# A change to a kernel

A Trainium2 kernel in raw Bass. Each change is traced through the code before it is run; then its result is given, and at the end why.

## The inputs

From the reference program:

~~~python
D_MODEL = 1024
BATCH = 1
SEQ = 512
DEPTH = 1
MEM_LEN = 256
POOL_WINDOWS = (2, 4, 8, 16)
POOL_GROUPS = 4
POOL_GROUP_DIM = D_MODEL // 8
POOL_DIM = POOL_GROUPS * POOL_GROUP_DIM
MLA_HEADS = 8
QK_NOPE_DIM = 128
QK_ROPE_DIM = 64
V_HEAD_DIM = 128
Q_LORA_RANK = 384
KV_LORA_RANK = 256
MLA_V_DIM = MLA_HEADS * V_HEAD_DIM
ROPE_THETA = 10000.0
Q_BLOCK = 128
XATTN_HEADS = 4
XATTN_HEAD_DIM = 128
XATTN_DIM = XATTN_HEADS * XATTN_HEAD_DIM
N_BRANCHES = 3
IN_SPLIT_SIZES = (POOL_DIM, Q_LORA_RANK, KV_LORA_RANK, QK_ROPE_DIM, XATTN_DIM, N_BRANCHES * D_MODEL)
D_IN = sum(IN_SPLIT_SIZES)
N_GROUPS = 4
EXPERTS_PER_GROUP = 8
N_EXPERTS = N_GROUPS * EXPERTS_PER_GROUP
TOP_K = 2
D_EXPERT = D_MODEL // 4
MOE_BLOCK = 128
RMS_EPS = 1e-6
NEG_INF = -1e30
DEPTH_2 = 2
HEAD_DIM = 64
A_Q_HEADS = 8
A_KV_HEADS = 2
WINDOW = 128
B_HEADS = 8
WIN_ROWS = 8
WIN_COLS = 16
QCOLS = 16
KCOLS = QCOLS + WIN_COLS
C_Q_HEADS = 8
C_KV_HEADS = 2
A_Q = A_Q_HEADS * HEAD_DIM
BRANCH_WIDTH = A_Q
def setup_inputs(seed=0):
    out = dict(first_inputs(seed))
    for name, value in second_inputs(seed + 1).items():
        if name != "x":
            out[name + "_2"] = value
    return out
def setup_inputs(seed=0):
    import zlib
    import numpy as np
    out = dict(_drawn_inputs(seed))
    spreads = {}
    factors = {'gate_b': 3.481,
     'q_norm_g': 3.494,
     'mem_norm_g': 3.924,
     'b_router_group': 5.914,
     'b_router_expert': 4.364,
     'ffn1_norm_2': 4.73,
     'mix_norm_2': 8.0,
     'sink_a_2': 8.0,
     'rpb_b_2': 6.037,
     'qnorm_c_2': 8.0,
     'knorm_c_2': 8.0,
     'ffn2_norm_2': 4.974,
     'final_norm_2': 2.728}
    for name, (base, spread) in spreads.items():
        noise = np.random.default_rng([zlib.crc32(name.encode()), seed]).standard_normal(out[name].shape)
        drawn = base * np.exp(spread * noise) if base else spread * noise
        out[name] = __import__('jax').numpy.asarray(drawn.astype(out[name].dtype))
    for name, factor in factors.items():
        out[name] = (out[name] * factor).astype(out[name].dtype)
    return out
~~~

## The kernel

This version passes the check below. Parts that the changes do not touch are left out, as marked.

~~~python
import math
from contextlib import ExitStack, contextmanager
import numpy as np
import concourse.bass as bass
from concourse import mybir
F32 = mybir.dt.float32
F32R = mybir.dt.float32r
I32 = mybir.dt.int32
ALU = mybir.AluOpType
ACT = mybir.ActivationFunctionType
AX = mybir.AxisListType
P = 128
D = 1024
DC = D // P
SEQ = 512
META = 16
L = SEQ + META
MEM = 256
HALF = L // 2
BANK = 512
N_ACC = 4
# ... lines 22 to 25 left out
PANEL = 8
# ... lines 27 to 29 left out
GATE, UP, DOWN = "gate", "up", "down"
# ... lines 31 to 38 left out
BLOCK = QUAD * P
EXIT_BANKS = (0, 2, 1, 3)
EXIT_CHUNKS = [2 * _b + _c for _b in EXIT_BANKS for _c in range(2)]
# ... lines 42 to 55 left out
EXPERTS = 32
N_GROUPS = 4
PER_GROUP = 8
# ... lines 59 to 63 left out
HID = 13
# ... lines 65 to 101 left out
    def next(self, name, k=1):
        self.n[name] = self.n.get(name, 0) + k
        return self.now(name)
# ... lines 105 to 109 left out
    def acc(self, b=None):
        if b is None:
            b, self.turn = self.turn, (self.turn + 1) % N_ACC
        return b, self.next(("acc", b))
    @contextmanager
    def loop(self, eng, times, first=0, **per):
        per = {(("acc", int(k[3:])) if k.startswith("acc") else k): v for k, v in per.items()}
        assert per["panel"] % 2 == 0, "a loop's body takes panels from both slots alike"
        before = dict(self.n)
# ... lines 119 to 145 left out
CAP = 64
OVERFLOW = 16
# ... lines 148 to 153 stand in the diff
PARTS = 3
class Step:
    def __init__(self, M, scores, lo, hi, turns, values, scale, mode="plain", table=None, head=None,
                 opens=False, closes=False, to=None, sink=None):
        self.M, self.scores, self.lo, self.hi, self.turns, self.values = M, scores, lo, hi, turns, values
        self.scale, self.mode, self.table, self.head = scale, mode, table, head
        self.opens, self.closes, self.to, self.sink = opens, closes, to, sink
# ... lines 161 to 164 left out
PRODUCTS = [Product(EDGE, True, 1, ("pool", 1)), Product(V_BANK, True, 0, ("pool", 2)), Product(EDGE, False, 2, ("dve", 1)),
# ... lines 166 to 176 left out
        self.table, self.sink, self.opens, self.closes, self.to, self.late = table, sink, opens, closes, to, late
class Shape:
    def __init__(self, wide, slots, stride, tiles, scale):
        self.wide, self.slots, self.stride, self.tiles, self.scale = wide, slots, stride, tiles, scale
# ... lines 181 to 191 left out
def build(nc, mem, x, meta, positions, tables, g1, g2, tab, w8, wp, wexp, y, rows_in, rows_out):
    ctx = ExitStack()
    def sb(name, shape, dt=F32):
        return ctx.enter_context(nc.sbuf_tensor(name, shape, dt))
    def sem(name):
        return ctx.enter_context(nc.semaphore(name))
    with ctx:
        X = sb("X", [P, DC, L])
        at = nc.sbuf_base
        h_hi = sb("h_hi", [P, DC, L], F32R)
        e_h_hi = nc.alloc_sbuf_tensor_at("e_h_hi", [P, 2 * W_COLS], F32, offset=at)
        at = nc.sbuf_base
        h_lo = sb("h_lo", [P, DC, L], F32R)
        e_h_lo = nc.alloc_sbuf_tensor_at("e_h_lo", [P, 2 * W_COLS], F32, offset=at)
        at = nc.sbuf_base
        fast_hi = sb("fast_hi", [P, QUAD, 7 * HALF], F32R)
        hid_hi = nc.alloc_sbuf_tensor_at("hid_hi", [P, HID, L], F32R, offset=at)
        e_hid_hi = nc.alloc_sbuf_tensor_at("e_hid_hi", [P, PARTS * W_COLS], F32, offset=at)
        tail_hi = nc.alloc_sbuf_tensor_at("tail_hi", [P, 7 * HALF], F32R, offset=at + 4 * DC * L)
        at = nc.sbuf_base
        fast_lo = sb("fast_lo", [P, QUAD, 7 * HALF], F32R)
        hid_lo = nc.alloc_sbuf_tensor_at("hid_lo", [P, HID, L], F32R, offset=at)
        e_hid_lo = nc.alloc_sbuf_tensor_at("e_hid_lo", [P, HID * L], F32, offset=at)
        tail_lo = nc.alloc_sbuf_tensor_at("tail_lo", [P, 7 * HALF], F32R, offset=at + 4 * DC * L)
        at = nc.sbuf_base
        merged = sb("merged", [P, DC, L])
        k2_hi_c = nc.alloc_sbuf_tensor_at("k2_hi_c", [P, 3 * HALF], F32R, offset=at + 4 * L)
        k2_lo_c = nc.alloc_sbuf_tensor_at("k2_lo_c", [P, 3 * HALF], F32R, offset=at + 4 * (L + 3 * HALF))
        k2_hi_a = nc.alloc_sbuf_tensor_at("k2_hi_a", [P, 2 * HALF], F32R, offset=at + 4 * (L + 6 * HALF))
# ... lines 221 to 226 stand in the diff
        w_hi = sb("w_hi", [P, 2, PANEL * P], F32R)
        e_w_hi = nc.alloc_sbuf_tensor_at("e_w_hi", [P, W_COLS], F32, offset=at)
        at = nc.sbuf_base
        w_lo = sb("w_lo", [P, 2, PANEL * P], F32R)
        e_w_lo = nc.alloc_sbuf_tensor_at("e_w_lo", [P, W_COLS], F32, offset=at)
# ... lines 232 to 237 stand in the diff
        kb = kv[:, 0:2 * L].rearrange("p (a c) -> p a c", a=2)
        vb = kv[:, 2 * L:].rearrange("p (a b c) -> p a b c", a=2, b=5)
        at = nc.sbuf_base
        s_all = sb("s_all", [P, 4 * BANK])
        sixth_hi = nc.alloc_sbuf_tensor_at("sixth_hi", [P, BLOCK], F32R, offset=at + 4 * 2 * L)
        s_sb = s_all[:, 0:3 * 5 * P].rearrange("p (a c) -> p a c", c=5 * P)
        slots = s_all[:, 0:(AHEAD + 1) * BANK].rearrange("p (a c) -> p a c", c=BANK)
        at = nc.sbuf_base
# ... lines 246 to 251 stand in the diff
        back_lo = nc.alloc_sbuf_tensor_at("back_lo", [P, 3 * BLOCK], F32R, offset=at)
        cs = sb("cs", [P, 2, L])
        at = nc.sbuf_base
        aux = sb("aux", [P, 2, 864])
        front_lo = nc.alloc_sbuf_tensor_at("front_lo", [P, 3 * BLOCK], F32R, offset=at)
        at_column = nc.alloc_sbuf_tensor_at("at_column", [P, 8, P], F32R, offset=at)
        at = nc.sbuf_base
        fourth_hi = sb("fourth_hi", [P, BLOCK], F32R)
        o_x_cols = nc.alloc_sbuf_tensor_at("o_x_cols", [P, 2 * BLOCK], F32, offset=at)
# ... lines 261 to 263 left out
        p1 = sb("p1", [P, N_G1])
        p2 = sb("p2", [P, N_G2])
        weigh = sb("weigh", [P, 2 * 2 + 2 * 2 + 3 * 2])
        sinks = sb("sinks", [P, 8 + 2 + 2])
        stat = sb("stat", [P, 2, AHEAD + 1])
# ... lines 269 to 274 stand in the diff
        ident, ones, pairs = table("ident"), table("ones"), table("pairs")
        route_at = COLUMNS["rising"][0]
        n_route = COLUMNS["before"][0] + P - route_at
        def route_table(name):
            at = COLUMNS[name][0] - route_at
            return masks[:, at:at + COLUMNS[name][1]]
# ... lines 281 to 301 left out
        acc_full = [sem(f"acc_full{i}") for i in range(N_ACC)]
        acc_free = [sem(f"acc_free{i}") for i in range(N_ACC)]
# ... lines 304 to 313 left out
        exp_done = sem("exp_done")
# ... lines 315 to 335 left out
        weighed = sem("weighed")
# ... lines 337 to 361 left out
        x_hi = sem("x_hi")
        root_inverse = sem("root_inverse")
# ... lines 364 to 369 stand in the diff
        rows_sent = sem("rows_sent")
        e_in = [[sem(f"e_in{i}_{j}") for j in range(2 * PARTS)] for i in range(2)]
# ... lines 372 to 377 left out
        last_in = [sem(f"last_in{i}") for i in range(2 * PARTS)]
        x_row_in = [sem(f"x_row_in{i}") for i in range(2)]
        x_turned = sem("x_turned")
        x_ready = sem("x_ready")
        up_used = sem("up_used")
# ... lines 383 to 386 left out
        down_used = sem("down_used")
        y_row = sem("y_row")
        y_row_out = [sem(f"y_row_out{i}") for i in range(2)]
        picked_in = [sem(f"picked_in{i}") for i in range(4)]
        summed = sem("summed")
        y_ready = sem("y_ready")
        y_out = sem("y_out")
        def acc(b, n):
            return ps[:, 2 * b:2 * b + 2, 0:HALF] if n == L else ps[:, 2 * b, 0:n]
        def as_acc(ap, n):
            return ap.rearrange("p (a c) -> p a c", a=2) if n == L else ap
        def acc_flat(b):
            return ps[:, 2 * b:2 * b + 2, :].rearrange("p a c -> p (a c)")
# ... lines 400 to 403 left out
        def grouped_pairs(kind, meta=True):
# ... lines 405 to 407 left out
            for j in range(4):
                for i in range(4):
# ... lines 410 to 418 left out
                    pairs.append(Pair(
# ... lines 420 to 424 left out
                        late=j == 3, turns=turns))
# ... lines 426 to 515 left out
        def stretch(tile, at, n=E_COLS):
            dims = tile[:, :, :] if len(tile.shape) == 3 else tile[:, :, :, :]
            flat_ = dims.rearrange("p a b -> p (a b)") if len(tile.shape) == 3 else dims.rearrange("p a b c -> p (a b c)")
            return flat_[:, at:at + n]
        e_w = [[[tile[:, W_COLS * i:W_COLS * (i + 1)] for i in range(PARTS)] for tile in (e_hid_hi, e_hid_lo)],
               [[stretch(merged, 0, W_COLS), stretch(merged, W_COLS, W_COLS), e_h_hi[:, 0:W_COLS]],
                [e_h_lo[:, 0:W_COLS], e_h_lo[:, W_COLS:2 * W_COLS], e_h_hi[:, W_COLS:2 * W_COLS]]]]
# ... lines 523 to 528 stand in the diff
        indices = flat(cs[:, :, :]).bitcast(I32)
        row_index, weight_index = indices[:, 0:2 * STEPS], indices[:, 2 * STEPS:2 * STEPS + PARTS * OVERFLOW]
        past = p_all[:, 512:512 + 8 * (STEPS + 1)].rearrange("p (a n) -> p a n", a=8)
        in_step = p_all[:, 768:768 + 8 * STEPS].rearrange("p (a n) -> p a n", a=8)
        e_act = [t32[:, i, 0:2 * P] for i in range(2)]
        a_cols = [t32[:, 2, 2 * P * i:2 * P * (i + 1)] for i in range(2)]
        o_act, o_cols = (t32[:, i, 2 * P:4 * P] for i in range(2))
        def exit_parts(tile, t):
            if t < 3:
                return [tile]
            return [tile.rearrange("p (h o c) -> p o h c", h=2, o=2)[:, o] for o in range(2)]
        def place(n):
            return 3 * (n // 2) + n % 2
        def o_place(m):
            return 3 * m + 2
        def o_weights(m, e, i):
            return e_w[0][e][i] if m == LAST_O else o_w[(PARTS * m + i) % 2][e]
# ... lines 546 to 588 left out
        def v_halves(m, first=False):
# ... lines 590 to 620 left out
        def _(pe):
# ... lines 622 to 628 left out
            def take(b=None):
                b, k = T.acc(b)
                pe.wait_ge(acc_free[b], k)
                return b
# ... lines 633 to 834 left out
            def out_proj(n):
                ready = (merged_ready, T.now("merged"))
                T.next("merged", DC)
                second = operand[0] is hid_hi
# ... lines 839 to 930 left out
            ins.then_inc(acc_full[b], 1)
            for t in range(4):
# ... lines 933 to 935 left out
                ins.then_inc(acc_full[t], 1)
            pe.wait_ge(counts_ready, 1)
# ... lines 938 to 943 left out
            ins.then_inc(acc_full[b], 1)
            b = take()
            for a in range(8):
                if a % 4 == 0:
# ... lines 948 to 953 stand in the diff
                    pe.wait_ge(x_ready, s)
                for c in range(DC):
                    ins = pe.transpose(acc_flat(0)[:, P * c:P * (c + 1)], x_rows[s % 2][:, P * c:P * (c + 1)], ident)
                ins.then_inc(x_turned, 1)
# ... lines 958 to 964 left out
            def down_rows(a_at, weights, bank=4):
                for f in range(2):
                    for half in range(2):
                        for e in range(2):
                            at = E_COLS * f + BANK * half
                            ins = pe.matmul(ps[CAP * e:CAP * (e + 1), bank + half, :], a_at[:, P * f + CAP * e:P * f + CAP * (e + 1)],
                                            weights[e][:, at:at + BANK], start=f == 0, stop=f == 1)
                return ins
# ... lines 973 to 976 left out
            def gate_up(n, i):
                if i == 0:
                    pe.wait_ge(x_ready, place(n) + 1)
                    if n > 1:
                        pe.wait_ge(a_done, n - 1)
                for e in range(2):
                    pe.wait_ge(e_in[n % 2][PARTS * e + i], 16 * (n // 2) + 16)
                up_half(2 + n % 2, i, x_cols[n % 2], [e_w[n % 2][e][i] for e in range(2)]).then_inc(up_used, 1)
            def turn(n):
# ... lines 986 to 988 left out
                elif n:
# ... lines 990 to 1001 stand in the diff
                    if m:
# ... lines 1003 to 1005 left out
                up_half(7, i, x_cols[2], [o_weights(m, e, i) for e in range(2)]).then_inc(o_used, 1)
            def o_turn(m):
                pe.wait_ge(o_done, m + 1)
                pe.wait_ge(a_ready, 2 * m + 2)
# ... lines 1010 to 1022 stand in the diff
                pe.wait_ge(acc_free[b], T.n[("acc", b)] + 1)
            turn_x(0)
            for m in range(OVERFLOW // 2):
# ... lines 1026 to 1050 left out
                if n + 3 < BASE_STEPS:
                    turn_x(place(n + 3))
                down(n + 1)
            o_turn(m)
# ... lines 1055 to 1068 stand in the diff
                pe.wait_ge(squares, 2 * DC + at + 1)
                sq = last_squares(c)
# ... lines 1071 to 1074 left out
            ins.then_inc(acc_full[b], 1)
            pe.wait_ge(joint_ready, 1)
            b = take(2)
            pe.matmul(ps[:, 2 * b, :], ones, joint_sum, start=True, stop=True).then_inc(acc_full[b], 1)
            def unit_pair(number, n, first, behind):
# ... lines 1080 to 1083 left out
                late = kind == DOWN and j == 0
# ... lines 1085 to 1087 left out
                def begun(i):
# ... lines 1089 to 1113 left out
                    by, count = PRODUCTS[i].low
# ... lines 1115 to 1130 left out
                def part(i, k, weights, low, opening=False, last=False):
# ... lines 1132 to 1238 left out
        def _(act):
# ... lines 1240 to 1244 left out
            def full(b=None):
                b, k = T.acc(b)
                act.wait_ge(acc_full[b], k)
                return b, k
# ... lines 1249 to 1266 left out
            def attention(steps, kind, base=0):
                def exps(t):
# ... lines 1269 to 1274 left out
                    if s.mode == "plain":
                        act.activation(out, score_bank(t)[0:s.M, s.lo:s.hi], ACT.Exp, bias=top,
                                       scale=s.scale, accum_out=total).then_inc(acc_free[b], 1)
# ... lines 1278 to 1300 left out
            def paired_attention(pairs, shape):
                base, turned = T.now("p_max"), T.now("p_turned")
                def exp(t, h):
# ... lines 1304 to 1415 left out
                    T.acc()
                attention(mla_steps(), "mla", g)
# ... lines 1418 to 1423 stand in the diff
            merge(SEQ, False, 0)
            act.activation(stat[:, 0, 0:1], table("eps"), ACT.Sqrt)
            for d in range(DC):
# ... lines 1427 to 1432 left out
                act.activation(h_hi[:, d, 0:SEQ], t32[:, 2 * (d % 2), 0:SEQ], ACT.Copy).then_inc(normed_hi, 1)
            b, k = full()
            T.next("panel")
            act.activation(logits_turned, ps[0:N_GROUPS + EXPERTS, 2 * b, :], ACT.Copy).then_inc(acc_free[b], 1)
            b, k = full()
            act.activation(token_root, ps[:, 2 * b, 0:4], ACT.Sqrt, bias=table("eps"), scale=1.0 / D).then_inc(acc_free[b], 1)
            T.acc()
            act.wait_ge(root_inverse, 1)
            for t in range(4):
                full(t)
                act.activation(h_rows[t], acc_flat(t), ACT.Copy, scale=token_root[:, t:t + 1]).then_inc(acc_free[t], 1)
                act.drain().then_inc(h_rows_ready, 1)
            act.wait_ge(max_ready, T.next("max"))
            z = t32[:, 0, 0:4 * (N_GROUPS + PER_GROUP)]
            act.activation(z, z, ACT.Exp).then_inc(exp_done, 1)
# ... lines 1448 to 1458 stand in the diff
                    act.wait_ge(a_turned, n - 1)
                act.activation(e_act[n % 2], ps[:, 2 + n % 2, 0:2 * P], ACT.Silu).then_inc(silu_done, 1)
            def o_silu_of(m):
                act.wait_ge(o_used, 2 * m + 2)
                if m:
                    act.wait_ge(o_turned, m)
                act.activation(o_act, ps[:, 7, 0:2 * P], ACT.Silu).then_inc(o_silu, 1)
            for m in range(OVERFLOW // 2):
                n = 2 * m
                if m:
                    o_silu_of(m - 1)
                silu_of(n)
                if m:
# ... lines 1472 to 1487 stand in the diff
            def pair_high(number, i):
# ... lines 1489 to 1495 left out
                act.activation(hi_at(number, i), src, ACT.Copy).then_inc(pair_hi, 1)
            def edge_copied(number, m):
# ... lines 1498 to 1500 left out
                act.activation(ps[:, W_BANK, 0:m], ps[:, bank_of(number, EDGE), 0:m], ACT.Copy).then_inc(w_begun, 1)
# ... lines 1502 to 1531 left out
            def operand_begun(step, d, gain, n, v):
# ... lines 1533 to 1537 left out
                act.activation(flat(v[:, 6:8, :] if high else v[:, 1:3, :]), x, ACT.Copy,
                               scale=gain[0][:, gain[1] + c:gain[1] + c + 1]).then_inc(v_scaled, 1)
# ... lines 1540 to 1543 left out
            def projected_chunk(step, d, gain, n):
                b, count = full(d % 2)
# ... lines 1546 to 1557 left out
            def ffn(step, n=L, chunk=None, load_layer=None):
# ... lines 1559 to 1571 left out
                for i, (kind, g, j) in enumerate(PLAN):
# ... lines 1573 to 1576 left out
                    late = before == UP and kind == DOWN
# ... lines 1578 to 1770 left out
        def _(ve):
            T = Tally()
            def full(b=None):
                b, k = T.acc(b)
                ve.wait_ge(acc_full[b], k)
                return b, k
            def skip(b=None):
                return T.acc(b)
            def settle():
                ve.drain()
# ... lines 1781 to 1999 left out
            def merge(n, deep, first, into, at=0, opens=False, between=()):
                by = at
                behind = list(between)
                def quarter(i):
# ... lines 2004 to 2011 left out
                    def up(d, g):
# ... lines 2013 to 2024 left out
                        tmp = t32[:, 2, 0:n]
# ... lines 2026 to 2028 left out
                        tmp = t32[:, 2:3, 0:n]
                        ve.tensor_tensor(merged[at], merged[at], tmp, ALU.add).then_inc(gate_used, 1)
                        if into:
                            settle()
                            hi, lo = (hid_hi, hid_lo) if first else (h_hi, h_lo)
# ... lines 2034 to 2066 left out
            def route():
                per, width = 4, N_GROUPS + PER_GROUP
                def wide4(ap, n):
                    return ap.unsqueeze(2).to_broadcast([P, per, n])
# ... lines 2071 to 2075 left out
                D = s_sb[:, 1, 0:per * EXPERTS]
                both = s_sb[:, 1, 128:128 + 2 * per * EXPERTS]
# ... lines 2078 to 2083 left out
                index = s_sb[:, 2, 256:256 + 2 * STEPS]
                w_rows = s_sb[:, 2, 320:320 + PARTS * OVERFLOW].rearrange("p (j q) -> p j q", q=PARTS)
                one_g, one_1, one_2, e_sel, tmp, others = (
                    s_sb[:, 0, 64 * i:64 * i + per * PER_GROUP].rearrange("p (t n) -> p t n", t=per) for i in range(6))
                one_g = one_g[:, :, 0:N_GROUPS]
                m_g, m_e, m_2, m, s_g, s_e, p_1, p_2, s_12 = (s_sb[:, 0, 400 + 4 * i:404 + 4 * i] for i in range(9))
                def tt(out, a, b, op):
                    ve.tensor_tensor(out, a, b, op)
                    settle()
                def reduce(out, a, op):
                    ve.tensor_reduce(out, a, AX.X, op)
                    settle()
# ... lines 2096 to 2126 left out
                for slot, one in enumerate((one_1, one_2)):
                    at = picks[:, per * EXPERTS * slot:per * EXPERTS * (slot + 1)]\
                        .rearrange("p (t j e) -> p t j e", t=per, j=N_GROUPS)
                    ve.tensor_tensor(at, one.unsqueeze(2).to_broadcast([P, per, N_GROUPS, PER_GROUP]), of_group, ALU.mult)
                ve.tensor_tensor(z[:, :, 0:N_GROUPS], g, wide4(m_g, N_GROUPS), ALU.subtract)
                settle()
                ve.memset(t32[:, 2, per * EXPERTS:(per + 1) * EXPERTS], 0.0)
                ve.tensor_tensor(t32[:, 2, 0:per * EXPERTS], picks[:, 0:per * EXPERTS], picks[:, per * EXPERTS:], ALU.add)\
# ... lines 2135 to 2140 stand in the diff
                ranks = ps[:, 2 * b, 0:per * EXPERTS]
                count = ps[:, 2 * b, per * EXPERTS:(per + 1) * EXPERTS]
                blocks = [P, EXPERTS, SEQ // CAP - 1]
                ve.scalar_tensor_tensor(more_than, count.unsqueeze(2).to_broadcast(blocks), 1.0 / CAP,
# ... lines 2145 to 2164 left out
                def in_steps(ap, n):
                    return ap.unsqueeze(2).to_broadcast([P, 2 * per, n])
# ... lines 2167 to 2176 left out
                for slot in range(2):
# ... lines 2178 to 2180 left out
                    ve.drain().then_inc(counts_ready, 1)
# ... lines 2182 to 2184 left out
                ve.tensor_scalar(index, ps[:, 2 * b, 0:2 * STEPS], NONE, None, ALU.add).then_inc(acc_free[b], 1)
                settle()
                ve.tensor_copy(row_index, index).then_inc(rows_ready, 1)
                reduce(owner, at_most, ALU.add)
                ve.tensor_scalar(owner, owner, float(PARTS * P), None, ALU.mult)
                settle()
# ... lines 2191 to 2213 stand in the diff
                    ve.tensor_tensor(h_lo[:, c, 0:n], t32[:, 2 * (c % 2), 0:n], h_hi[:, c, 0:n].bitcast(F32),
                                     ALU.subtract).then_inc(h_ready, 1)
# ... lines 2216 to 2230 left out
            ve.memset(weigh[:, :], 1.0)
            ve.memset(q_root[:, :], 1.0)
# ... lines 2233 to 2238 stand in the diff
                    ve.wait_ge(normed_hi, uses[c])
                    ve.tensor_tensor(lo(c), t32[:, 2 * (c % 2), 0:n], hi(c).bitcast(F32), ALU.subtract).then_inc(h_ready, 1)
# ... lines 2241 to 2377 left out
            def h_low(d):
                ve.wait_ge(normed_hi, uses[d])
                ve.tensor_tensor(h_lo[:, d, 0:SEQ], t32[:, 2 * (d % 2), 0:SEQ], h_hi[:, d, 0:SEQ].bitcast(F32),
                                 ALU.subtract).then_inc(h_ready, 1)
            for d in range(DC):
# ... lines 2383 to 2385 left out
                else:
                    ve.drain().then_inc(moe_go, 1)
# ... lines 2388 to 2390 left out
                if d < DC - 1:
                    add_square(SEQ, X[:, d:d + 1, META:L])
                h_low(d)
# ... lines 2394 to 2400 stand in the diff
                ve.tensor_tensor(x_cols[to].rearrange("p (c n) -> p c n", n=P), acc_flat(0).rearrange("p (c n) -> p c n", n=P),
                                 gains, ALU.mult).then_inc(x_ready, 1)
# ... lines 2403 to 2405 left out
            def take_a(n):
                ve.wait_ge(a_turned, n + 1)
                ve.tensor_copy(a_cols[n % 2], ps[:, 6, 0:2 * P]).then_inc(a_ready, 1)
            def o_multiply(m):
                ve.wait_ge(o_silu, m + 1)
                ve.tensor_tensor(o_act, ps[:, 7, 2 * P:4 * P], o_act, ALU.mult).then_inc(o_done, 1)
            def take_o(m):
# ... lines 2413 to 2419 stand in the diff
                    o_multiply(m - 1)
                else:
# ... lines 2422 to 2432 left out
                if m == LAST_O:
                    o_multiply(m)
                take_a(n + 1)
# ... lines 2436 to 2452 stand in the diff
                        ve.wait_ge(pair_in[number % 2], 16 * (1 + number % 2) * (number // 2 + 1))
                        first = pair_raw(number, 0)
# ... lines 2455 to 2457 left out
                    ve.tensor_tensor(s_bank(number, S3), first, pair_raw(number, 1), ALU.subtract).then_inc(s_three, 1)
                elif i == S2 and not opening(number):
                    settle()
                    ve.tensor_tensor(s_bank(number, S2), pair_raw(number, RAW[A22]), s_bank(number, S3), ALU.subtract).then_inc(s_two, 1)
                elif i == S2:
                    ve.wait_ge(s_one, number + 1)
                    ve.tensor_tensor(s_bank(number, S2), s_one_at(number), pair_raw(number, 0), ALU.subtract).then_inc(s_two, 1)
                else:
                    settle()
                    ve.tensor_tensor(s_bank(number, S4), pair_raw(number, 2), s_bank(number, S2), ALU.subtract).then_inc(s_four, 1)
# ... lines 2468 to 2541 left out
            def ffn(step, n, ended):
# ... lines 2543 to 2553 left out
                for i, (kind, g, j) in enumerate(PLAN):
# ... lines 2555 to 2557 left out
                    late = before == UP and kind == DOWN
# ... lines 2559 to 2636 left out
            def mixer(n, at, number):
# ... lines 2638 to 2644 left out
                for kind in "abc":
                    if kind == "b":
                        with T.loop(ve, 2, **(PAIRED_LOOP if meta else CLOSING_LOOP)) as g:
                            for c in range(2):
# ... lines 2649 to 2676 left out
                                def chunk(to, c=c, g=g):
                                    cols, count = (slice(0, META), META) if to == "meta" else (slice(META, L), BANK)
# ... lines 2679 to 2823 left out
            b, count = full(0)
# ... lines 2825 to 2842 left out
            def invert_final(half):
                ve.wait_ge(acc_free[final_root[0]], final_root[1] + 1)
                part = last_root[:, SEQ // 2 * half:SEQ // 2 * (half + 1)]
# ... lines 2846 to 2862 left out
        def _(pool):
# ... lines 2864 to 2929 left out
            def w_gather(m, i):
# ... lines 2931 to 2936 left out
                for e in range(2):
                    at = PARTS * (2 * m + e) + i
                    pool.indirect_dma_start(o_weights(m, e, i), None, w_table, bass.IndirectOffsetOnAxis(weight_index[:, at:at + 1], 0),
                                            bounds_check=EXPERTS * PARTS * P - 1, oob_is_err=False).then_inc(o_loaded(m, e, i)[0], 16)
            def y_scatter(s, step):
                pool.wait_ge(y_row, s + 1)
                pool.indirect_dma_start(rows_out, bass.IndirectOffsetOnAxis(row_index[:, step:step + 1], 0), y_rows[s % 2], None,
                                        bounds_check=2 * SEQ - 1, oob_is_err=False).then_inc(y_row_out[s % 2], 16)
            pool.wait_ge(rows_sent, 16 * 4)
            pool.wait_ge(rows_ready, 1)
            x_gather(place(0), 0)
            x_gather(place(1), 1)
            pool.wait_ge(rows_ready, 2)
            w_gather(0, 0)
# ... lines 2951 to 2956 stand in the diff
                    w_gather(m, 0)
                if n + 3 < BASE_STEPS:
                    x_gather(place(n + 3), n + 3)
# ... lines 2960 to 2966 left out
                y_scatter(place(n), n)
                if m < LAST_O:
# ... lines 2969 to 2976 stand in the diff
            pair_lows(0, (A12, A22))
            for step in range(2 * LAYERS):
# ... lines 2979 to 3009 left out
        def _(sp):
# ... lines 3011 to 3044 left out
            def e_load(n, i):
                if n > 1:
                    sp.wait_ge(*e_used(n - 2, i))
                for e in range(2):
                    sp.dma_start(e_w[n % 2][e][i], wexp[PARTS * (2 * n + e) + i, :, :]).then_inc(e_in[n % 2][PARTS * e + i], 16)
            sp.wait_ge(moe_go, 1)
            e_load(0, 0)
            e_load(0, 1)
            for t in range(4):
                sp.wait_ge(h_rows_ready, t + 1)
                sp.dma_start(rows_in[P * t:P * (t + 1), :], h_rows[t]).then_inc(rows_sent, 16)
            e_load(0, 2)
            e_load(1, 0)
            sp.wait_ge(x_row_in[0], 16)
            e_load(1, 1)
            e_load(1, 2)
# ... lines 3061 to 3068 stand in the diff
                    sp.dma_start(picked[slot][t], rows_out[at:at + P, :]).then_inc(picked_in[t], 16)
            sp.wait_ge(summed, 5)
            load_pair(0)
            sp.wait_ge(picked_used, 1)
            load_pair(1)
            for step in range(2 * LAYERS):
                number = PAIRS * step
                for i, (kind, g, j) in enumerate(PLAN):
# ... lines 3077 to 3079 left out
                    if step % 2 == 0 and kind == DOWN and g == len(GROUPS) - 1 and j == 1:
                        sp.wait_ge(hid_ready, 3 * UNIT_PAIRS * (step + 1))
# ... lines 3082 to 3100 left out
    at = 0
# ... lines 3102 to 3110 left out
        at, n = COLUMNS[name]
# ... lines 3112 to 3130 left out
    put("count", np.tile(np.arange(P), (P, 1)))
# ... lines 3132 to 3136 left out
    after = np.where(p[None, :] <= p[:, None], 0, NEG)
    put("causal", np.concatenate([np.zeros((P, SEQ - P)), after], axis=1))
    before = np.where(p[None, :] >= p[:, None], 0, NEG)
# ... lines 3140 to 3158 left out
    def cols(w, n, k_chunks, width=P):
# ... lines 3160 to 3221 left out
        def two_heads(at, j, within=np.arange(64)):
# ... lines 3223 to 3225 left out
        at = {"a": 0, "b": 768, "c": 2304}
# ... lines 3227 to 3246 left out
def expert_panels(a):
    out = []
    for e in range(EXPERTS):
        both = np.concatenate([a["w_gate_e"][0][e], a["w_up_e"][0][e]], axis=1)
# ... lines 3251 to 3268 left out
        at = np.where(seen, (2 * WIN_COLS - 1) * (key_row - row + 7) + off, 15 * (2 * WIN_COLS - 1))
        at = np.broadcast_to(at, (8, WIN_COLS, 8, KEY_COLS)).reshape(P, BLOCK_KEYS)
# ... lines 3271 to 3295 left out
def kernel(**inputs):
# ... lines 3297 to 3304 left out
    rows_out = nc.dram_tensor("rows_out", (2 * SEQ, D), F32).ap()
# ... lines 3306 to 3309 left out
~~~

## The check

Each version is built for the chip and then run in the instruction-level simulator with its race detector on. The run must end, and the outputs must be finite and agree with the reference within bounds. A version can fail by a data race, a semaphore race, a deadlock, NaN or inf, wrong values, a read of memory that it has not written, or a refusal by the build. The simulator fills memory that was never written with NaN and refuses most reads of bytes that still belong to an earlier tile.

## Change 1, to the kernel above

~~~diff
--- before.py
+++ after.py
@@ -148,6 +148,8 @@
 STEPS = (EXPERTS + OVERFLOW) // 2
 BASE_STEPS = EXPERTS // 2
 LAST_O = OVERFLOW // 2 - 1
+LATE_STEPS = (BASE_STEPS - 1, STEPS - 1)
+LATE_BANKS = (2, 6)
 NONE = 1024.0
 E_COLS = PANEL * P
 W_COLS = 2 * E_COLS
@@ -221,6 +223,7 @@
         at = nc.sbuf_base
         raw = sb("raw", [P, 2, PANEL * P])
         staged = nc.alloc_sbuf_tensor_at("staged", [P, 8 * HALF], F32, offset=at)
+        late_raw = nc.alloc_sbuf_tensor_at("late_raw", [P, 2, 1024], F32R, offset=at)
         k3_hi = nc.alloc_sbuf_tensor_at("k3_hi", [P, 7 * HALF], F32R, offset=at + 4 * 8 * HALF)
         k3_lo = nc.alloc_sbuf_tensor_at("k3_lo", [P, 7 * HALF], F32R, offset=at + 4 * 15 * HALF)
         at = nc.sbuf_base
@@ -232,6 +235,8 @@
         qb = sb("qb", [P, 4, L])
         at = nc.sbuf_base
         kv = sb("kv", [P, 2 * L + 2 * 5 * P])
+        late_kb = nc.alloc_sbuf_tensor_at("late_kb", [P, 1024], F32R, offset=at)
+        late_vb = nc.alloc_sbuf_tensor_at("late_vb", [P, 1024], F32R, offset=at + 4 * 2 * L)
         third_hi = nc.alloc_sbuf_tensor_at("third_hi", [P, BLOCK], F32R, offset=at + 4 * L)
         fifth_hi = nc.alloc_sbuf_tensor_at("fifth_hi", [P, BLOCK], F32R, offset=at + 4 * (2 * L + GRID_W))
         k2_lo_a = nc.alloc_sbuf_tensor_at("k2_lo_a", [P, 2 * HALF], F32R, offset=at + 4 * (2 * L + GRID_W + BLOCK))
@@ -246,6 +251,7 @@
         p_all = sb("p_all", [P, 2 * 2 * 3 * P])
         front_hi = nc.alloc_sbuf_tensor_at("front_hi", [P, 3 * BLOCK], F32R, offset=at)
         at_step = nc.alloc_sbuf_tensor_at("at_step", [P, 8, 2 * STEPS], F32R, offset=at + 4 * 1024)
+        late_split = nc.alloc_sbuf_tensor_at("late_split", [P, 8, 4], F32R, offset=at + 4 * (1024 + 8 * 2 * STEPS))
         pT = p_all[:, 0:2 * 5 * P].rearrange("p (a b c) -> p a b c", a=2, b=5)
         at = nc.sbuf_base
         t32 = sb("t32", [P, 3, L])
@@ -269,6 +275,7 @@
         share = sb("share", [P, 2 * 4])
         q_root = sb("q_root", [P, 2 * 17])
         nought = sb("nought", [P, 1])
+        late_share = sb("late_share", [P, 2])
         ps = ctx.enter_context(nc.psum_tensor("ps", [P, 2 * N_ACC, BANK], F32))
         def table(name):
             return const[:, COLUMNS[name][0]:COLUMNS[name][0] + COLUMNS[name][1]]
@@ -364,6 +371,11 @@
         route_in = sem("route_in")
         moe_go = sem("moe_go")
         o_cleared = sem("o_cleared")
+        blank_ready = sem("blank_ready")
+        blanked = sem("blanked")
+        late_share_ready = sem("late_share_ready")
+        late_hi_done = sem("late_hi_done")
+        late_lo_done = sem("late_lo_done")
         counts_ready = sem("counts_ready")
         rows_ready = sem("rows_ready")
         h_rows_ready = sem("h_rows_ready")
@@ -523,6 +535,9 @@
         o_w = [[e_w_hi[:, 0:W_COLS], e_w_lo[:, 0:W_COLS]], [flat(raw[:, :, :]), s_all[:, 0:W_COLS]]]
         x_rows = [stretch(qb, 0), stretch(qb, E_COLS)]
         y_rows = [stretch(kb, 0), stretch(vb, 0)]
+        late_hi = [late_kb[:, :], late_raw[:, 0, :]]
+        late_lo = [late_vb[:, :], late_raw[:, 1, :]]
+        late_at = [stretch(hid_hi, PARTS * W_COLS, SEQ), stretch(hid_lo, PARTS * W_COLS, SEQ)]
         h_rows = x_rows + y_rows
         x_cols = [stretch(aux, 0), p_all[:, 0:E_COLS], o_x_cols[:, :]]
         picked = [[stretch(merged, E_COLS * i) for i in range(4)], x_rows + x_cols[0:2]]
@@ -948,6 +963,11 @@
                     pe.wait_ge(counts_ready, 2 + a // 4)
                 ins = pe.matmul(ps[:, 2 * b, 0:2 * STEPS], at_column[:, a, :], at_step[:, a, :], start=a == 0, stop=a == 7)
             ins.then_inc(acc_full[b], 1)
+            pe.wait_ge(counts_ready, 4)
+            b = take()
+            for a in range(8):
+                ins = pe.matmul(ps[:, 2 * b, 0:4], at_column[:, a, :], late_split[:, a, :], start=a == 0, stop=a == 7)
+            ins.then_inc(acc_full[b], 1)
             def turn_x(s):
                 pe.wait_ge(x_row_in[s % 2], 16 * (s // 2) + 16)
                 if s:
@@ -990,12 +1010,13 @@
                     pe.wait_ge(o_ready, n // 2)
                 turn_a(e_act[n % 2]).then_inc(a_turned, 1)
             def down(n):
+                late = n == BASE_STEPS - 1
                 pe.wait_ge(a_ready, n + 1)
-                if n:
+                if n and not late:
                     pe.wait_ge(y_row, place(n))
                 for e in range(2):
                     pe.wait_ge(e_in[n % 2][PARTS * e + 2], 16 * (n // 2) + 16)
-                down_rows(a_cols[n % 2], [e_w[n % 2][e][2] for e in range(2)]).then_inc(down_used, 1)
+                down_rows(a_cols[n % 2], [e_w[n % 2][e][2] for e in range(2)], LATE_BANKS[0] if late else 4).then_inc(down_used, 1)
             def o_gate_up(m, i):
                 if i == 0:
                     pe.wait_ge(x_ready, o_place(m) + 1)
@@ -1010,13 +1031,11 @@
                 turn_a(o_act).then_inc(o_turned, 1)
             def o_down(m):
                 pe.wait_ge(o_ready, m + 1)
-                if m == LAST_O:
-                    pe.wait_ge(x_ready, STEPS)
-                else:
+                if m < LAST_O:
                     pe.wait_ge(y_row, o_place(m))
                 for e in range(2):
                     pe.wait_ge(*o_loaded(m, e, 2))
-                down_rows(o_cols, [o_weights(m, e, 2) for e in range(2)], 0 if m == LAST_O else 4).then_inc(down_used, 1)
+                down_rows(o_cols, [o_weights(m, e, 2) for e in range(2)], LATE_BANKS[1] if m == LAST_O else 4).then_inc(down_used, 1)
             for b in range(N_ACC):
                 pe.wait_ge(acc_free[b], T.n[("acc", b)] + 1)
             for b in range(N_ACC):
@@ -1055,14 +1074,29 @@
             o_down(m)
             for b in range(N_ACC):
                 take(b)
-            for t in range(4):
-                for half in range(2):
-                    if t == 3 or half == 0:
-                        pe.wait_ge(summed, t + half + 1)
-                    for c in EXIT_CHUNKS[4 * half:4 * half + 4]:
-                        ins = pe.transpose(ps[:, c, P * t:P * (t + 1)], picked[0][t][:, P * c:P * (c + 1)], ident)
-                        if t == 3 and c % 2:
-                            ins.then_inc(acc_full[c // 2], 1)
+            pe.wait_ge(y_row, STEPS - 2)
+            pe.wait_ge(x_ready, STEPS)
+            def turn_picked(t, half):
+                pe.wait_ge(summed, t + 1 + (half if t == 3 else 0))
+                for c in EXIT_CHUNKS[4 * half:4 * half + 4]:
+                    pe.transpose(ps[:, c, P * t:P * (t + 1)], picked[0][t][:, P * c:P * (c + 1)], ident)
+            def late_rows(c):
+                for late, (hi, lo) in enumerate(zip(late_hi, late_lo)):
+                    for part in (hi, lo):
+                        ins = pe.matmul(ps[:, c, :], part[:, P * c:P * (c + 1)], late_at[late], start=False, stop=late == 1 and part is lo,
+                                        skip_group_check=True)
+                return ins
+            for t in range(3):
+                turn_picked(t, 0)
+            pe.wait_ge(late_lo_done, 4)
+            for t in range(3):
+                turn_picked(t, 1)
+            for half in range(2):
+                turn_picked(3, half)
+                for c in EXIT_CHUNKS[4 * half:4 * half + 4]:
+                    ins = late_rows(c)
+                    if c % 2:
+                        ins.then_inc(acc_full[c // 2], 1)
             b = take(0)
             upper = slice(P // 2, P)
             for at, c in enumerate(EXIT_CHUNKS):
@@ -1418,6 +1452,9 @@
             several(4)
             merge(SEQ, True, 1)
             act.dma_start(masks[:, 0:n_route], tables[:, route_at:route_at + n_route]).then_inc(route_in, 16)
+            act.wait_ge(blank_ready, 1)
+            for t in range(8):
+                act.dma_start(rows_out[P * t:P * (t + 1), :], o_x_cols[:, :]).then_inc(blanked, 16)
             for g in range(3):
                 T.acc()
             last_of_panel()
@@ -1448,11 +1485,24 @@
             T.next("exp")
             T.acc()
             T.acc()
+            T.acc()
             def keep_rows(s):
                 act.wait_ge(down_used, s + 1)
                 if s > 1:
                     act.wait_ge(y_row_out[s % 2], 16 * (s // 2))
-                act.activation(y_rows[s % 2], acc_flat(0 if s == STEPS - 1 else 2), ACT.Copy).then_inc(y_row, 1)
+                act.activation(y_rows[s % 2], acc_flat(2), ACT.Copy).then_inc(y_row, 1)
+            def late_high(late):
+                act.wait_ge(down_used, STEPS - 1 + late)
+                if late == 0:
+                    act.wait_ge(late_share_ready, 1)
+                    act.wait_ge(y_row_out[0], 16 * (STEPS // 2 - 1))
+                for half in range(2):
+                    act.activation(late_hi[late][:, BANK * half:BANK * (half + 1)], ps[:, LATE_BANKS[late] + half, :], ACT.Copy,
+                                   scale=late_share[:, late:late + 1]).then_inc(late_hi_done, 1)
+            def weigh_picked(t):
+                act.wait_ge(picked_in[t], 32)
+                for first in exit_parts(picked[0][t], t):
+                    act.activation(first, first, ACT.Copy, scale=share[:, t:t + 1]).then_inc(weighed, 1)
             def silu_of(n):
                 act.wait_ge(up_used, 2 * n + 2)
                 if n > 1:
@@ -1472,16 +1522,17 @@
                     keep_rows(o_place(m - 1))
                 keep_rows(place(n))
                 silu_of(n + 1)
-                if m == LAST_O:
-                    o_silu_of(m)
-                keep_rows(place(n + 1))
-            keep_rows(o_place(m))
+                if m < LAST_O:
+                    keep_rows(place(n + 1))
+            o_silu_of(m)
+            late_high(0)
+            weigh_picked(0)
+            weigh_picked(1)
+            late_high(1)
+            weigh_picked(2)
+            weigh_picked(3)
             for b in range(N_ACC):
                 T.acc(b)
-            for t in range(4):
-                act.wait_ge(picked_in[t], 32)
-                for first in exit_parts(picked[0][t], t):
-                    act.activation(first, first, ACT.Copy, scale=share[:, t:t + 1]).then_inc(weighed, 1)
             def sum_root(n=L, b=None):
                 b, k = full(b)
                 act.activation(as_acc(t32[:, 1, 0:n], n), acc(b, n), ACT.Sqrt, scale=1.0 / D).then_inc(acc_free[b], 1)
@@ -2135,6 +2186,15 @@
                   .then_inc(counts_ready, 1)
                 ve.tensor_tensor(z[:, :, N_GROUPS:], e_sel, wide4(m_e, PER_GROUP), ALU.subtract)
                 ve.drain().then_inc(max_ready, 1)
+                ve.wait_ge(exp_done, T.next("exp"))
+                reduce(s_g, z[:, :, 0:N_GROUPS], ALU.add)
+                reduce(s_e, z[:, :, N_GROUPS:], ALU.add)
+                ve.reciprocal(s_g, s_g)
+                ve.reciprocal(s_e, s_e)
+                settle()
+                prob = z[:, :, N_GROUPS:]
+                tt(prob, prob, wide4(s_e, PER_GROUP), ALU.mult)
+                reduce(p_1, prob, ALU.max)
                 for t in range(4):
                     skip(t)
                 b, k = full()
@@ -2191,23 +2251,25 @@
                 tt(w_rows, owner.unsqueeze(2).to_broadcast([P, OVERFLOW, PARTS]),
                    route_table("w_row").unsqueeze(1).to_broadcast([P, OVERFLOW, PARTS]), ALU.add)
                 ve.tensor_copy(weight_index, w_rows.rearrange("p j q -> p (j q)")).then_inc(rows_ready, 1)
-                ve.wait_ge(exp_done, T.next("exp"))
-                reduce(s_g, z[:, :, 0:N_GROUPS], ALU.add)
-                reduce(s_e, z[:, :, N_GROUPS:], ALU.add)
-                ve.reciprocal(s_g, s_g)
-                ve.reciprocal(s_e, s_e)
-                settle()
-                prob = z[:, :, N_GROUPS:]
-                tt(prob, prob, wide4(s_e, PER_GROUP), ALU.mult)
-                for p_, one in ((p_1, one_1), (p_2, one_2)):
-                    tt(tmp, prob, one, ALU.mult)
-                    reduce(p_, tmp, ALU.add)
+                tt(tmp, prob, one_2, ALU.mult)
+                reduce(p_2, tmp, ALU.add)
                 tt(s_12, p_1, p_2, ALU.add)
                 ve.reciprocal(s_12, s_12)
                 settle()
                 tt(s_12, s_12, s_g, ALU.mult)
                 tt(share[:, 0:per], p_1, s_12, ALU.mult)
                 tt(share[:, per:], p_2, s_12, ALU.mult)
+                late_shares = s_sb[:, 0, 480:496].rearrange("p (a n) -> p a n", n=2)
+                tt(late_shares, in_step[:, :, LATE_STEPS[0]::LATE_STEPS[1] - LATE_STEPS[0]], in_steps(share[:, :], 2), ALU.mult)
+                ve.tensor_scalar(late_split[:, :, 0:2], late_shares, 1.0, None, ALU.mult)
+                settle()
+                ve.tensor_tensor(late_split[:, :, 2:4], late_shares, late_split[:, :, 0:2].bitcast(F32), ALU.subtract)
+                ve.drain().then_inc(counts_ready, 1)
+                b, k = full()
+                ve.tensor_reduce(late_share[:, :], ps[:, 2 * b, 0:4].rearrange("p (q n) -> p n q", n=2), AX.X, ALU.add)\
+                  .then_inc(acc_free[b], 1)
+                ve.drain().then_inc(late_share_ready, 1)
+                return index
             def h_parts(n):
                 def lo_part(c, use):
                     ve.wait_ge(normed_hi, use)
@@ -2233,6 +2295,7 @@
             ve.memset(nought[:, :], 0.0)
             ve.memset(aux[:, 1, SEQ:], 0.0)
             ve.memset(merged[:, :, :], 0.0)
+            ve.memset(o_x_cols[:, :], 0.0).then_inc(blank_ready, 1)
             ve.wait_ge(const_in, 2 * 16)
             def parts_of(n, src, gain, hi, lo, in_):
                 def lo_part(c):
@@ -2394,7 +2457,7 @@
             add_square(SEQ, X[:, DC - 1:DC, META:L])
             ve.drain().then_inc(sums_ready, 1)
             ve.wait_ge(route_in, 16)
-            route()
+            index = route()
             def take_x(s, to):
                 ve.wait_ge(x_turned, s + 1)
                 gains = p1[:, G1["ffn"]:G1["ffn"] + DC].unsqueeze(2).to_broadcast([P, DC, P])
@@ -2413,7 +2476,13 @@
                 ve.wait_ge(o_turned, m + 1)
                 ve.tensor_copy(o_cols, ps[:, 6, 0:2 * P]).then_inc(o_ready, 1)
             take_x(0, 0)
+            for late, step in enumerate(LATE_STEPS):
+                for t in range(4):
+                    ve.tensor_scalar(late_at[late][:, P * t:P * (t + 1)], route_table("count"), float(P * t),
+                                     index[:, STEPS + step:STEPS + step + 1], ALU.add, ALU.is_equal)
+            settle()
             ve.memset(s_all[:, :], 0.0).then_inc(o_cleared, 1)
+            ve.wait_ge(blanked, 16 * 8)
             for m in range(OVERFLOW // 2):
                 n = 2 * m
                 if m:
@@ -2436,17 +2505,31 @@
                 if n + 3 < BASE_STEPS:
                     take_x(place(n + 3), 1)
             take_o(m)
+            def late_low(late):
+                if late == 0:
+                    ve.wait_ge(y_row_out[1], 16 * (STEPS // 2 - 1))
+                for half in range(2):
+                    ve.wait_ge(late_hi_done, 2 * late + half + 1)
+                    cols = slice(BANK * half, BANK * (half + 1))
+                    ve.scalar_tensor_tensor(late_lo[late][:, cols], ps[:, LATE_BANKS[late] + half, :], late_share[:, late:late + 1],
+                                            late_hi[late][:, cols].bitcast(F32), ALU.mult, ALU.subtract).then_inc(late_lo_done, 1)
+            def sum_picked(t):
+                both = zip(exit_parts(picked[0][t], t), exit_parts(picked[1][t], t))
+                for half, (first, second) in enumerate(both):
+                    ve.wait_ge(weighed, t + half + 1)
+                    ve.scalar_tensor_tensor(first, second, share[:, 4 + t:5 + t], first, ALU.mult, ALU.add).then_inc(summed, 1)
+            late_low(0)
+            sum_picked(0)
+            sum_picked(1)
+            late_low(1)
+            sum_picked(2)
+            sum_picked(3)
             final_gain, first_gain = p1[:, G1["final"]:G1["final"] + DC], p1[:, G1["ffn1"]:G1["ffn1"] + DC]
             ve.tensor_tensor(joint_gain, final_gain, first_gain, ALU.mult)
             ve.tensor_tensor(joint_weight, final_gain, final_gain, ALU.mult)
             settle()
             ve.tensor_scalar(joint_weight, joint_weight, EPS, None, ALU.add)
             settle()
-            for t in range(4):
-                both = zip(exit_parts(picked[0][t], t), exit_parts(picked[1][t], t))
-                for half, (first, second) in enumerate(both):
-                    ve.wait_ge(weighed, t + half + 1)
-                    ve.scalar_tensor_tensor(first, second, share[:, 4 + t:5 + t], first, ALU.mult, ALU.add).then_inc(summed, 1)
             def pair_sum(number, i):
                 if i == S3:
                     if opening(number):
@@ -2951,6 +3034,7 @@
             x_gather(o_place(0), BASE_STEPS)
             w_gather(0, 1)
             x_gather(place(2), 2)
+            pool.wait_ge(blanked, 16 * 8)
             for m in range(OVERFLOW // 2):
                 n = 2 * m
                 if m:
@@ -2969,8 +3053,8 @@
                     w_gather(m, 2)
                 if n + 4 < BASE_STEPS:
                     x_gather(place(n + 4), n + 4)
-                y_scatter(place(n + 1), n + 1)
-            y_scatter(o_place(m), BASE_STEPS + m)
+                if m < LAST_O:
+                    y_scatter(place(n + 1), n + 1)
             sum_one(0)
             pair_lows(0, (A11, S1))
             sum_one(1)
@@ -3061,8 +3145,11 @@
             for n in range(2, BASE_STEPS, 2):
                 for pair, i in ((n, 0), (n, 1), (n + 1, 0), (n, 2), (n + 1, 1), (n + 1, 2)):
                     e_load(pair, i)
+            sp.wait_ge(up_used, 2 * BASE_STEPS)
+            sp.wait_ge(x_turned, STEPS)
+            sp.wait_ge(blanked, 16 * 8)
             for i in range(2):
-                sp.wait_ge(y_row_out[i], 16 * (STEPS // 2))
+                sp.wait_ge(y_row_out[i], 16 * (STEPS // 2 - 1))
             for t in range(4):
                 for slot in range(2):
                     at = SEQ * slot + P * t
~~~

### Trace

1. Hunks in order.
   - Constants: STEPS = 24, BASE_STEPS = 16, LAST_O = 7, so LATE_STEPS = (15, 23); LATE_BANKS = (2, 6).
   - New views: `late_raw` over `raw`, `late_kb`/`late_vb` over `kv`, `late_split` in `p_all`, `late_at` at the ends of `hid_hi`/`hid_lo`. New tile `late_share`, five new semaphores.
   - PE: a 4-column matmul for the shares, late downs to banks 2-3 and 6-7, and an exit that transposes `picked`, then adds `late_rows` with `start=False`.
   - ACT: eight blanking DMAs to `rows_out`, one more `T.acc()`, `late_high`, reordered `weigh_picked`.
   - VE: the probability block moves up; `late_split`, `late_share`, `late_at`, `late_low`, reordered sums.
   - Pool/SP: waits on `blanked`, two scatters fewer, lower `y_row_out` counts.

2. Do the counts agree? `place(15)` = 3·7+1 = 22 and `o_place(7)` = 23, so places 22 and 23 are late. `keep_rows` runs for s = 0..21, so `y_row` ends at 22 = `STEPS - 2`. Each parity gets 11 scatters, matching `16 * (STEPS // 2 - 1)` = 176. `down(15)` is the 23rd `down_used` and `o_down(7)` the 24th; `late_high` waits for 23 and 24. `summed` reaches 5 (t = 3 counts twice), and `turn_picked` waits 1, 2, 3, then 4 and 5. These agree.

3. Blanking: eight DMAs of 16 make 128. The memset of `o_x_cols` (2·512 columns) signals `blank_ready`. VE waits for `blanked` before its loop can write `x_cols[2]`; Pool waits before its loop's first scatter and SP before reading. Whether anything left out touches `o_x_cols` before the DMAs is not shown. Rows of late picks stay zero in `rows_out`, so their gathered values are zero.

4. Does the earlier `exp_done` wait deadlock? ACT reaches Exp only after `root_inverse` and the four h_rows copies. The increment of `root_inverse` is left out. But the `full()` just after the moved block waits for a matmul whose `take()` reuses one of four accumulators that those copies free. The passing version therefore needed `root_inverse` before that point, and nothing else stands between it and the moved block. No cycle. `p_1` as the maximum of `prob` equals the masked sum over `one_1`, the top expert.

5. The share matmul: `counts_ready` rises 1, 2, 3, then 4 after `late_split`. PE, ACT and VE each advance the turn once. `late_split` occupies columns 1408..1440 of 1536. `in_step[:, :, 15::8]` picks columns 15 and 23, giving [P, 8, 2], which matches `in_steps(share, 2)`. The reduction "p (q n) -> p n q" adds high and low parts. `late_at` spans 6144..6656 of 6864 columns and `index` is read before `memset(s_all)`, with a settle between. Sound.

6. Bank conflicts. `down(15)` writes banks 2-3 after `a_ready` 16, which follows `a_turned` and the products read from those banks. `o_down(7)` writes 6-7 after `o_ready` 8; `take_o` has then read bank 6 and `o_multiply` bank 7. ACT and VE alternate banks through `late_hi_done`. The exit writes chunks 0,1,4,5 first, after `take(b)`, `y_row` 22 and `x_ready` 24, and chunks 2,3,6,7 after `late_lo_done` 4, by which time both engines have read banks 2, 3, 6, 7. Closed.

7. Buffers under the late parts. `late_kb` is `y_rows[0]`, written after `y_row_out[0]` 176; `late_vb` after `y_row_out[1]` 176; `late_raw` after the 24th down. The readers at the end are PE's `late_rows`. `third_hi`, `fifth_hi` and `staged` overlap these tiles, and their first writers have their waits in left-out lines. A race there is possible, not shown.

8. Now the accumulation, with bank c = 0 by hand. `turn_picked` gives four fp32 transposes into columns 0:128, 128:256, 256:384, then, for t = 3, 384:512. After that `late_rows(c)` issues four matmuls over all 512 columns, each `start=False`. Are the written bits set in columns 0..383 at that moment?

9. That depends on whether a transpose starts a group. In the passing code `turn_x` transposes into the same columns of `acc_flat(0)` 24 times with no flag given, and each result must overwrite the previous one. The Trainium skill's PSUM page says a matmul without `first_mm` adds where the bit is set, and that an fp32 transpose sets its bits. On that account the second `turn_x` would add to the first if the default carried no `first_mm`. So these transposes carry it.

10. The same page says `first_mm` clears the bits of the whole 2 KiB bank on the quadrants written, not only of its own columns. Trip t = 0 sets bits 0..127. Trip t = 1 clears all 512 and sets 128..255. Trip t = 2 leaves only 256..383. Trip t = 3, issued just before `late_rows`, leaves only 384..511. The data of t = 0..2 remains, with clear bits. The page's remark that four packed transposes are fine rests on nothing accumulating afterwards, which was true of the removed exit.

11. First `late_rows` matmul, late 0 high part, `start=False`: columns 384..511 add to the picked sum; columns 0..383 find clear bits and overwrite it. The other three then add. For tokens 0..383 the bank ends with the contribution of steps 15 and 23 only, zero for most tokens. Nothing reseeds the bank between t = 3's transpose and `late_rows`; `skip_group_check=True` silences a check but changes no bit.

12. Size of the error: three quarters of the tokens lose their routed expert sum from all 22 other steps before X is updated, and both following layers work on that X. The values stay finite.

13. Weighing: counts, banks, blanking and the moved softmax close. The possible race on `staged` or `third_hi` rests on unseen lines. The overwrite in step 11 is met on every schedule, provided the fp32 transpose clears its bank as a starting matmul does, which `turn_x` supports. The forecast is finite wrong values.

Verdict before the run: it gives wrong values (chance of passing: 27 in 100).

### Result

The version read memory that it had not written, or went out of bounds.

~~~text
RuntimeError: Attempt to read data for sbuf tensor kv (id: 33) accessed memory that's potentially conflicting with
  - late_vb_67 (line 239, 
~~~

## Trying a fix

The message, cut after `late_vb_67 (line 239,`, reports a read through `kv` of bytes last owned by `late_vb`. Before the change `keep_rows` wrote `vb` columns 0..1023 through `kv`. Afterwards `fifth_hi` and `k2_lo_a` (512 + 528 columns) take over from column `2 * L + GRID_W`, never the first `GRID_W` columns of `vb`. The new `late_vb` starts at `2 * L` and takes those too. The reader stands in left-out lines; likely a grid read runs `GRID_W` columns past `kb`. A repair must leave those columns owned by `kv` when they are read. Starting `late_vb` at `2 * L + GRID_W` does so: its 1024 columns fit inside the 1040 that the two FFN tiles already take. `late_kb` is not named; `late_raw` and `late_split` lie over other tensors.

~~~diff
--- before.py
+++ after.py
@@ -237,5 +237,5 @@
         kv = sb("kv", [P, 2 * L + 2 * 5 * P])
         late_kb = nc.alloc_sbuf_tensor_at("late_kb", [P, 1024], F32R, offset=at)
-        late_vb = nc.alloc_sbuf_tensor_at("late_vb", [P, 1024], F32R, offset=at + 4 * 2 * L)
+        late_vb = nc.alloc_sbuf_tensor_at("late_vb", [P, 1024], F32R, offset=at + 4 * (2 * L + GRID_W))
         third_hi = nc.alloc_sbuf_tensor_at("third_hi", [P, BLOCK], F32R, offset=at + 4 * L)
         fifth_hi = nc.alloc_sbuf_tensor_at("fifth_hi", [P, BLOCK], F32R, offset=at + 4 * (2 * L + GRID_W))
~~~

The gap columns keep the finite row that `keep_rows(21)` wrote through `kv`, and the wait on `y_row_out[1]` still protects the scatter. The tile ends 16 columns before `k2_lo_a`, so space is no new risk. That both FFN tiles are rewritten before the mixer reads is likely, not printed. The larger risk is the fault of steps 8 to 12 of the trace: cleared written bits would give wrong values at the end, which this stop would have hidden. Chance of passing: 52 in 100.

The patched version gave wrong values.

~~~text
output 0 (1, 512, 1024): relative error 9.251e-01 (under 2e-2 is asked for); farthest at (0, 81, 463): -6.230036735534668 for 6.829052925109863
~~~

### A second try, on top of the first

The first try's fault is gone: the run now ends and compares values. The fault that it hid is the one of trace steps 8 to 11. Relative error is 9.251e-01, farthest at token 81, among tokens 0..383. In each bank `turn_picked` issues four `pe.transpose` calls; each starts anew and clears the bank's written bits, so after t = 3 only columns 384..511 have theirs set. `late_rows`, with `start=False`, then overwrites columns 0..383. A repair that has `late_rows` add onto the picked sums must keep all 512 bits set over them. A product with `ident` gives the same transposed chunk and takes the flags: `start=t == 0` clears each bank once, and the later three find clear bits in their own columns, overwrite and set them. That keeps the order of the exit and its waits.

~~~diff
--- before.py
+++ after.py
@@ -1080,5 +1080,6 @@
                 pe.wait_ge(summed, t + 1 + (half if t == 3 else 0))
                 for c in EXIT_CHUNKS[4 * half:4 * half + 4]:
-                    pe.transpose(ps[:, c, P * t:P * (t + 1)], picked[0][t][:, P * c:P * (c + 1)], ident)
+                    pe.matmul(ps[:, c, P * t:P * (t + 1)], picked[0][t][:, P * c:P * (c + 1)], ident, start=t == 0, stop=False,
+                              skip_group_check=True)
             def late_rows(c):
                 for late, (hi, lo) in enumerate(zip(late_hi, late_lo)):
~~~

Every bank gets one clearing product at t = 0, and the sixteen matmuls of `late_rows` per pair of parts then add over all 512 columns. Counts, waits and banks stay as they were. The keyword `skip_group_check` is already used on `matmul` in `late_rows`. Remaining risks are a numerical loss in the identity product, which should be far below 2e-2, and a second value fault in left-out routing lines, such as an overlap with the `p_1` computed early. Chance of passing: 82 in 100.

The patched version passed the check.

The pass confirms the second patch: it alone followed the wrong-values run, and it cures the overwrite, with no wait added and no part of the change given up. The reader of `kv` stays a guess at left-out lines, and the patched version was not run on a chip. The first try's "ends 16 columns before `k2_lo_a`" is false: `late_vb` overlaps that tile and ends 16 columns before its end.

## Why change 1 failed

The first rule is the check's own: most reads of bytes that still belong to another tile are refused. Before the change, `keep_rows` wrote this span as `y_rows[1]`, a slice of `kv`, so the expert rows put no second name over it.

The second rule is in the Trainium skill's PSUM page: a starting matmul clears the written bits of its whole bank on the quadrants it writes, and a later one without the flag overwrites where a bit is clear. The old exit added nothing after its transposes.

A chip keeps no tile names. The earlier kernel passed with leftover expert rows in that span, so other finite leftovers there should do no harm. From the code, only the checker objects to the first fault (not run on a chip).

The trace in hindsight. Step 7 went wrong. It asked about races with other aliases, `third_hi` and `fifth_hi`, but not who reads `kv` under its own name afterwards. The printed layout gave a hint: `fifth_hi` starts past the start of `vb`, and no printed alias from before the change covers the columns in between. The read itself is not printed, so the failure could be suspected but not proved.

Steps 8 to 11 hold. The first stop hid their fault, the run after the first try showed wrong values, and the patched version passed once the products with `ident` took `start=t == 0`. That fits the inference of step 9 that `pe.transpose` starts a group by default, but the pass alone does not prove it: transposes that left no bits set would also have let `late_rows` overwrite their sums. Step 13 forecast finite wrong values without weighing the check on tile ownership, which stopped the run first.

To carry over. When a change lays a new named tensor over an existing tile, check every later read through the old name for bytes not rewritten under it, as well as the order of accesses. When it adds onto packed transposes, check which written bits the last one leaves set.
